# A change to a kernel

A Trainium2 kernel in Tile. Each change is traced through the code before it is run; then its result is given, and at the end why.

## The inputs

From the reference program:

~~~python
D_MODEL = 1024
BATCH = 1
SEQ = 512
DEPTH = 1
HEAD_DIM = 64
Q_BLOCK = 128
A_HEADS = 4
A_PATTERNS = ((128, 1), (512, 4), (2048, 16))
A_GROUPS = 3
A_WIDTH = A_HEADS * HEAD_DIM
B_HEADS = 4
B_WIDTH = B_HEADS * HEAD_DIM
IDX_HEADS = 4
IDX_DIM = 64
TOPK_MAX = 256
C_HEADS = 4
C_WIDTH = C_HEADS * HEAD_DIM
C_LORA_W = 32
C_LORA_A = 32
C_LORA_G = 64
C_LORA_V = 16
C_IN = 3 * C_WIDTH + C_LORA_W + C_LORA_A + C_LORA_G
C_GN_EPS = 64e-5
D_HEADS = 4
D_INNER = D_HEADS * HEAD_DIM
D_GROUPS = 2
D_STATE = 64
D_CONV = 4
D_CHUNK = 128
D_XBC = D_INNER + 2 * D_GROUPS * D_STATE
D_NORM_EPS = 1e-5
N_BRANCH = 4
BRANCH_WIDTH = 256
N_EXPERT_GROUPS = 4
EXPERTS_PER_GROUP = 8
N_EXPERTS = N_EXPERT_GROUPS * EXPERTS_PER_GROUP
TOP_K_EXPERTS = 2
D_EXPERT = 512
MOE_BLOCK = 128
LN_EPS = 1e-5
DEEPNORM_ALPHA = (2 * DEPTH) ** 0.25
DEEPNORM_BETA = (8 * DEPTH) ** -0.25
IN_WIDTH = sum(size for _, size in IN_SEGMENTS)
_first_inputs = first_inputs
_narrow_inputs = first_inputs
def setup_inputs(seed=0):
    out = dict(first_inputs(seed))
    for name, value in second_inputs(seed + 1).items():
        if name != "x":
            out[name + "_2"] = value
    return out
def setup_inputs(seed=0):
    import zlib
    import numpy as np
    out = dict(_drawn_inputs(seed))
    spreads = {}
    factors = {'ctx_2': 8.0,
     'c_ctx_2': 5.579,
     'b_ada_2': 8.0,
     'g_attn_2': 8.0,
     'w_in_2': 3.884,
     'g_qa_2': 8.0,
     'w_uq_2': 8.0,
     'g_kva_2': 8.0,
     'w_ukv_2': 6.491,
     'g_mla_q_2': 8.0,
     'g_mla_k_2': 8.0,
     'g_na_q_2': 8.0,
     'g_na_k_2': 8.0,
     'rpb_2': 8.0,
     'w_mla_o_2': 6.539,
     'w_na_o_2': 4.628,
     'w_out_2': 3.965,
     'g_mlp_2': 6.758}
    for name, (base, spread) in spreads.items():
        noise = np.random.default_rng([zlib.crc32(name.encode()), seed]).standard_normal(out[name].shape)
        drawn = base * np.exp(spread * noise) if base else spread * noise
        out[name] = jnp.asarray(drawn.astype(out[name].dtype))
    for name, factor in factors.items():
        out[name] = (out[name] * factor).astype(out[name].dtype)
    return out
~~~

## The kernel

This version passes the check below. Parts that the changes do not touch are left out, as marked.

~~~python
import math
from contextlib import ExitStack
import numpy as np
import concourse.bass as bass
import concourse.tile as tile
from concourse import mybir
F32 = mybir.dt.float32
F32R = mybir.dt.float32r
I32 = mybir.dt.int32
U32 = mybir.dt.uint32
AF = mybir.ActivationFunctionType
OP = mybir.AluOpType
AX = mybir.AxisListType
D = 1024
T = 512
# ... lines 16 to 22 left out
    P = 128
# ... lines 24 to 130 left out
def run(g):
    try:
        while True:
            next(g)
    except StopIteration as e:
        return e.value
def weave(main, fill, k):
    owed = 0.0
    while True:
        try:
            next(main)
        except StopIteration as e:
            return e.value
        owed += k
        while owed >= 1:
            owed -= 1
            next(fill, None)
        yield
# ... lines 149 to 160 left out
class Kernel:
    def __init__(self, tc, A, es):
        self.tc, self.nc, self.A, self.es = tc, tc.nc, A, es
# ... lines 164 to 173 left out
        self.ps_bufs = bufs
        self.pp = es.enter_context(self.tc.tile_pool(name=self.nm("ps"), bufs=1, space=bass.MemoryType.PSUM))
    def nm(self, s):
        self.uid += 1
        return f"{s}_{self.uid}"
    def ps(self, tag="mm", shape=(128, 512)):
        b = self.ps_bufs[tag]
        return self.pp.tile(list(shape), F32, name=self.nm("p" + tag), tag=tag, bufs=b)
    def mm(self, out, lhsT, rhs, start, stop):
        self.nc.tensor.matmul(out, lhsT, rhs, start=start, stop=stop)
    def load_w(self, src2d, n0, n, kc=None, k0=0):
        if kc is None:
            kc = src2d.shape[0] // 128
        raw = self.wp.tile([128, kc, n], F32, name=self.nm("wr"), tag="wr", bufs=self.wr_bufs)
# ... lines 188 to 190 left out
        kc, n = raw.shape[1], raw.shape[2]
        hi = self.wp.tile([128, kc, n], F32R, name=self.nm("wh"), tag="wh", bufs=self.wh_bufs)
        lo = self.wp.tile([128, kc, n], F32R, name=self.nm("wl"), tag="wl", bufs=self.wh_bufs)
# ... lines 194 to 199 left out
    def weights(self, src2d, n0, n, kc=None, k0=0):
# ... lines 201 to 221 left out
    def t512(self, dt=F32, shape=(128, 512)):
        return self.tpool.tile(list(shape), dt, name=self.nm("t"), tag="t512", bufs=self.t_bufs)
    def t1024(self, shape=(128, 1024), dt=F32):
        return self.tpool.tile(list(shape), dt, name=self.nm("t"), tag="t1024", bufs=self.t2_bufs)
    def small(self, shape, dt=F32, bufs=6):
        w = int(np.prod(shape[1:]))
        tag = "s8" if w <= 8 else "s32" if w <= 32 else "s128"
        return self.tpool.tile(list(shape), dt, name=self.nm("s"), tag=tag, bufs={"s8": 24, "s32": 12, "s128": 6}[tag])
    def block1_load(self, bp):
        nc, A = self.nc, self.A
# ... lines 232 to 235 left out
        pv = bp.tile([128, w], F32, name="pv")
        nc.sync.dma_start(pv, A["pv1"])
        self.pv, o = {}, 0
# ... lines 239 to 242 left out
        nc, A = self.nc, self.A
# ... lines 244 to 260 left out
        nc, pv, b = self.nc, self.pv, self.b
        V, S = nc.vector, nc.scalar
# ... lines 263 to 292 left out
        nc, pv, b = self.nc, self.pv, self.b
        V, S = nc.vector, nc.scalar
        cs = slice(128 * p, 128 * p + 128)
        col = lambda n: pv[n][:, p:p + 1]
        t512 = self.t512
        ch = lambda t: t.rearrange("p (c l) -> p c l", l=64)
        pu = self.ps("at")
# ... lines 300 to 302 left out
        pa = self.ps("at")
# ... lines 304 to 315 left out
        wr = t512()
        V.tensor_sub(ch(wr), ch(cum)[:, :, 63:64].to_broadcast([128, 8, 64]), ch(cum))
        Wr = t512()
        S.activation(Wr, wr, AF.Exp, scale=-EM05)
# ... lines 320 to 324 left out
        pn = self.ps("at")
# ... lines 326 to 334 left out
        V.scalar_tensor_tensor(km, km, 1.0, k, op0=OP.add, op1=OP.mult)
# ... lines 336 to 347 left out
        V.scalar_tensor_tensor(rkk, r, col("rk"), km, op0=OP.mult, op1=OP.mult)
        pb = self.ps("at")
# ... lines 350 to 355 left out
        p864 = lambda: ch(self.ps("at"))
# ... lines 357 to 369 left out
                p_ = self.ps("at").rearrange("p (c x) -> p c x", x=128)
# ... lines 371 to 412 left out
            p_ = self.ps("at").rearrange("p (c x) -> p c x", x=128)
# ... lines 414 to 419 left out
        Q = t864()
# ... lines 421 to 423 left out
        V.tensor_tensor(PT, PT, prod(M1, BWn), op=OP.add)
        ph = p864()
# ... lines 426 to 439 left out
        py = p864()
# ... lines 441 to 448 left out
        pm = self.ps("at")
# ... lines 450 to 453 left out
        pvr = self.ps("at")
        self.mm(pvr, b["blk1"], sq, True, True)
        rs = t512()
        S.activation(rs, pvr, AF.Sqrt, scale=1.0 / 64, bias=self.eps[64e-5])
# ... lines 458 to 461 left out
        pg2 = self.ps("at")
        self.mm(pg2, lw[64:128, cs], act[64:128], True, True)
        V.tensor_tensor(Y, Y, pg2, op=OP.mult)
        ob(p, Y)
    def branch_d(self, ob):
        nc, pv, b = self.nc, self.pv, self.b
        V, S = nc.vector, nc.scalar
        t512 = self.t512
# ... lines 470 to 479 left out
        V.tensor_tensor(e[R], u[R], e[R], op=OP.min)
        S.activation(e[R], e[R], AF.Exp)
        V.tensor_scalar(q[R], e[R], 1.0, None, op0=OP.add)
        S.activation(dt[R], q[R], AF.Ln)
        V.tensor_scalar(q[R], q[R], 1.0, None, op0=OP.subtract)
        z = t512()
        V.tensor_scalar(z[R], q[R], 0.0, None, op0=OP.is_equal)
# ... lines 487 to 491 left out
        V.scalar_tensor_tensor(dt[R], u[R], 0.0, q[R], op0=OP.max, op1=OP.add)
# ... lines 493 to 496 left out
        V.tensor_scalar(u[R], dt[R], al[R], None, op0=OP.mult)
# ... lines 498 to 505 left out
        pt = self.ps("tr")
# ... lines 507 to 557 left out
            p = self.ps("at")
# ... lines 559 to 567 left out
            p = self.ps("at")
# ... lines 569 to 580 left out
            p = self.ps("at")
# ... lines 582 to 607 left out
            p, po = self.ps("at"), self.ps("at")
# ... lines 609 to 621 left out
            pm = self.ps("at")
# ... lines 623 to 638 left out
        per = 4 // kt
# ... lines 640 to 656 left out
        V, S = nc.vector, nc.scalar
# ... lines 658 to 690 left out
                    ps = self.ps("at").rearrange("p (a x) -> p a x", a=2)[:, :, :nk]
# ... lines 692 to 699 left out
                po = self.ps("at").rearrange("p (a x) -> p a x", a=4)
# ... lines 701 to 713 left out
        lo = self.t512()
        V.tensor_tensor(lo[R], NM[0][R], NM[1][R], op=OP.min)
        V.tensor_tensor(lo[R], lo[R], NM[2][R], op=OP.min)
# ... lines 717 to 728 left out
                ps = self.ps("at")
# ... lines 730 to 736 left out
        V, S = nc.vector, nc.scalar
# ... lines 738 to 744 left out
        raw = self.wp.tile([128, 8, 132], F32, name=self.nm("wr"), tag="wr", bufs=self.wr_bufs)
# ... lines 746 to 782 left out
                    ps = self.ps("at")
# ... lines 784 to 802 left out
                ps = self.ps("at")
# ... lines 804 to 813 left out
            po = self.ps("at").rearrange("p (a x) -> p a x", a=4)
# ... lines 815 to 833 left out
        V = nc.vector
# ... lines 835 to 849 left out
        V, S = self.nc.vector, self.nc.scalar
# ... lines 851 to 855 left out
        rs, nm = self.small([128, 1]), self.small([128, 1])
# ... lines 857 to 859 left out
        V.tensor_scalar(out, x, rs, nm, op0=OP.mult, op1=OP.add)
        V.tensor_mul(out, out, g)
        V.tensor_add(out, out, b)
    def out_ln1(self, mh, ml, x1d, x1):
        nc, A = self.nc, self.A
        V = nc.vector
        xs = [self.t1024() for _ in range(4)]
        for t in range(4):
            nc.sync.dma_start(xs[t], A["x"][0, t * 128:(t + 1) * 128, :])
        for jj in range(4):
            w = self.weights(A["w_out"][0], 256 * jj, 256)
            for t in range(0, 4, 2):
                p = self.ps().rearrange("p (a x) -> p a x", a=2)
                for i in range(2):
                    self.form_a(p[:, i], (mh, ml), range(8), slice(128 * (t + i), 128 * (t + i) + 128), w, 0, 256)
                    cs = slice(256 * jj, 256 * jj + 256)
                    V.scalar_tensor_tensor(xs[t + i][:, cs], xs[t + i][:, cs], ALPHA, p[:, i], op0=OP.mult, op1=OP.add)
        g = self.t1024()
        nc.sync.dma_start(g, ap_of(A["ln1_g"], 0, [[0, 128], [1, D]]))
        b = self.t1024()
        nc.sync.dma_start(b, ap_of(A["ln1_b"], 0, [[0, 128], [1, D]]))
# ... lines 881 to 887 stand in the diff
        iota = self.c["iota"]
        wr = tl([128, 8, 36], "rw")
        nc.sync.dma_start(wr[:, :, 0:4], A["r_group"][0].rearrange("(c p) n -> p c n", p=128))
        nc.sync.dma_start(wr[:, :, 4:36], A["r_expert"][0].rearrange("(c p) n -> p c n", p=128))
        br = tl([128, 36], "rb")
# ... lines 893 to 895 left out
        pl = self.ps("at").rearrange("p (a x) -> p a x", a=4)
        for t in range(4):
            xt = tl([128, 8, 128], f"x1t{t % 2}")
            for k in range(0, 8, 4):
                pt = self.ps("tr")
# ... lines 901 to 941 left out
        V.tensor_tensor(r4, r4, den.to_broadcast([128, 4, 2]), op=OP.mult)
# ... lines 943 to 950 left out
        pf = self.ps("at").rearrange("p (a x) -> p a x", a=4)
# ... lines 952 to 955 left out
        pc = self.ps("at")
# ... lines 957 to 966 left out
        V.tensor_scalar(nov, cnt, 64.0, None, op0=OP.is_gt)
        V.tensor_scalar(dv, pos, 64.0, None, op0=OP.is_ge)
# ... lines 969 to 979 left out
        V.tensor_scalar(isov, dv, 1.0, None, op0=OP.min)
        V.scalar_tensor_tensor(so, so, 31.0, dv, op0=OP.add, op1=OP.add)
        V.tensor_sub(so, so, ek)
        V.tensor_tensor(so, so, isov, op=OP.mult)
# ... lines 984 to 991 left out
        V.tensor_scalar(ge, dd, 0.0, None, op0=OP.is_ge)
        V.scalar_tensor_tensor(oc, dd, 1.0, ge, op0=OP.is_le, op1=OP.mult)
        V.tensor_tensor(dd, dd, oc, op=OP.mult)
        par, s128 = tl([128, 4, 2], "par"), tl([128, 4, 2], "s128")
        V.tensor_reduce(par, dd, axis=AX.X, op=OP.add)
        V.scalar_tensor_tensor(s128, par, 64.0, pm, op0=OP.mult, op1=OP.add)
# ... lines 998 to 1014 left out
        pt, po = self.ps("at"), self.ps("at")
        n = 0
        for t in range(4):
            for k in range(2):
                e1, e2 = tl([128, 128], f"e1{n % 2}"), tl([128, 64], f"e2{n % 2}")
                V.tensor_scalar(e1, iota, s128[:, t, k:k + 1], None, op0=OP.is_equal)
                V.tensor_scalar(e2, iota[:, 0:64], pm[:, t, k:k + 1], None, op0=OP.is_equal)
                self.mm(pt[:, 0:32], e1, oc[:, n].rearrange("p a c -> p (a c)"), n == 0, n == 7)
# ... lines 1023 to 1029 stand in the diff
            V.scalar_tensor_tensor(f[:, 1], f[:, 1], -1.0, z, op0=OP.add, op1=OP.add)
# ... lines 1031 to 1037 stand in the diff
        V.tensor_tensor(b2, bc(ov), bi, op=OP.is_gt)
        V.tensor_mul(b1, b1, b2)
        V.tensor_tensor(b1, b1, bc(iota[:, 0:32]), op=OP.mult)
        fe = tl([1, 17], "fe")
        V.tensor_reduce(fe[:, 0:16], b1, axis=AX.X, op=OP.add)
# ... lines 1043 to 1061 stand in the diff
                    self.tp(p[:, 128 * i:128 * i + rows], xg[:rows, 128 * (k + i):128 * (k + i) + 128])
                S.copy(xt[:, k:k + 4, :rows], p.rearrange("p (a x) -> p a x", a=4)[:, :, :rows])
            pgu = []
            for name in ("e_gate", "e_up"):
                p = self.ps()
                for h in range(2):
                    w = [wtile(name, e, h) for e in es_]
                    for k in range(4):
# ... lines 1070 to 1075 stand in the diff
            V.tensor_tensor(s[:rows], s[:rows], pgu[1][:rows], op=OP.mult)
            ht = mp.tile([128, 4, 128], F32, name=self.nm("ht"), tag="s2", bufs=4)
            p = self.ps("tr")
            for i in range(4):
                self.tp(p[:, 128 * i:128 * i + rows], s[:rows, 128 * i:128 * i + 128])
            S.copy(ht[:, :, :rows], p.rearrange("p (a x) -> p a x", a=4)[:, :, :rows])
            py = [self.ps("at") for _ in range(2)]
            for h in range(2):
                w = [wtile("e_down", e, h) for e in es_]
                for f in range(2):
                    for half in range(2):
                        for i in range(n):
# ... lines 1088 to 1104 stand in the diff
        nb = nc.values_load(ie[0:1, 16:17], min_val=0, max_val=16)
        with tc.For_i(0, nb, 1) as b:
            er = mp.tile([1, 1], I32, name="er", tag="er", bufs=1)
            nc.sync.dma_start(er, eid[:, bass.ds(b, 1)])
# ... lines 1109 to 1130 stand in the diff
                y = tl(D)
# ... lines 1132 to 1137 stand in the diff
        pv = gp.tile([128, 2, w], F32, name="pv2")
        nc.sync.dma_start(pv, A["pv2"].rearrange("l p w -> p l w"))
# ... lines 1140 to 1151 left out
    def ada(self, l):
        nc, A = self.nc, self.A
        V, S = nc.vector, nc.scalar
        wa = A["w_ada_2"][l]
        cv = self.cvec.rearrange("p (k v) -> p k v", v=2)
        for part in (1, 0, 2, 4, 3, 5):
# ... lines 1158 to 1173 left out
            else:
                pt = self.ps("tr")
# ... lines 1176 to 1185 left out
            yield
    def rstd(self, shape, ss, n, eps=1e-6):
        r = self.small(shape)
# ... lines 1189 to 1194 stand in the diff
        xn = []
        for x in xs:
            y, ss = self.t1024(), self.small([128, 1])
            S.activation(y, x, AF.Square, accum_out=ss)
            r = self.rstd([128, 1], ss, D)
            V.tensor_scalar(y, x, r, None, op0=OP.mult)
            xn.append(y)
# ... lines 1202 to 1209 stand in the diff
            p = p[:, 0:128 * nt]
            S.activation(hi[-1][:, k % 2], p, AF.Identity, scale=a[:, k:k + 1], bias=sh[:, k:k + 1])
# ... lines 1212 to 1217 stand in the diff
        n = len(kcs)
# ... lines 1219 to 1228 left out
    def lora(self, l, col, nch, gain, h, nt):
        V, S = self.nc.vector, self.nc.scalar
        N = 128 * nt
# ... lines 1232 to 1239 stand in the diff
                s_ = self.t512()[:, 0:N]
                S.activation(s_, p, AF.Square)
# ... lines 1242 to 1247 stand in the diff
                self.mm(pr[:, t:t + 1], sq[i][:, 128 * t:128 * t + 128], self.c["ones"][:, 0:1], i == 0, i == nch - 1)
        r = self.rstd([128, nt], pr[:, 0:nt], 128 * nch)
        return (hi, lo), r
    def heads_t(self, src, gain, dst, lo, hi, per):
        for i in range(lo, hi, per):
            pt = self.ps("tr")
# ... lines 1254 to 1259 left out
    def mla_qkv(self, l, h, nt, ctx, want_q):
        nc, A, V, S = self.nc, self.A, self.nc.vector, self.nc.scalar
        pv = self.pv2[l]
# ... lines 1263 to 1273 left out
        def rope(dst, src, tab, k, n):
# ... lines 1275 to 1282 left out
                                sw(sg)[:, :, :, i].to_broadcast([128, n, 2, 8]), op=OP.mult)
# ... lines 1284 to 1290 stand in the diff
                for t in range(nt):
# ... lines 1292 to 1298 stand in the diff
                V.reduce_sum(ss, hv(sq), axis=AX.X)
                r = self.rstd([128, 8], ss, 96)
                V.tensor_tensor(hv(mq[t]), hv(mq[t]), r[:, :, None].to_broadcast([128, 8, 96]), op=OP.mult)
                qr = hv(mq[t])[:, :, 64:96]
# ... lines 1303 to 1309 stand in the diff
            p = self.ps("tr")
            self.fa(p[:, 0:32], h, t, wr, 0, 32)
            k_ = self.small([128, 1, 32])
# ... lines 1313 to 1322 stand in the diff
                self.fa(p, ck, t, w, 512 * half, 512, range(2))
                pv4 = p.rearrange("p (h x) -> p h x", h=4)
                S.activation(hv(kn)[:, 4 * half:4 * half + 4, 0:64], pv4[:, :, 0:64], AF.Copy, scale=rk[:, t:t + 1])
                S.activation(Vt[t][:, 256 * half:256 * half + 256].rearrange("p (h x) -> p h x", h=4), pv4[:, :, 64:128],
# ... lines 1327 to 1335 left out
            k2 = self.small([128, 1, 32])
# ... lines 1337 to 1343 stand in the diff
        pv = self.pv2[l]
        N = 128 * nt
        out = []
        for s, g in ((0, "nq"), (1, "nk")):
# ... lines 1348 to 1354 stand in the diff
                    p = self.ps()[:, 0:256]
                    self.fa(p, h, t, w, 0, 256)
                    sq, ss = self.t512()[:, 0:256], self.small([128, 4])
                    S.activation(sq, p, AF.Square)
                    v4 = lambda a: a.rearrange("p (h x) -> p h x", h=4)
                    V.reduce_sum(ss, v4(sq), axis=AX.X)
                    r = self.rstd([128, 4], ss, 64)
                    xn = self.t512()[:, 0:256]
# ... lines 1363 to 1368 stand in the diff
            w = self.weights(self.w2in[l], 3104 + 1024 + 256 * jj, 256)
            for t in range(nt):
# ... lines 1371 to 1381 stand in the diff
                for i in range(n):
                    self.tp(p[:, 128 * i:128 * i + 128], P[:, 128 * (j + i):128 * (j + i) + 128])
# ... lines 1384 to 1392 left out
    def softmax_rows(self, P, src, m, scale):
        V, S = self.nc.vector, self.nc.scalar
        l = self.small([128, 1])
        V.tensor_scalar(m, m, -scale, None, op0=OP.mult)
        S.activation(P, src, AF.Exp, scale=scale, bias=m, accum_out=l)
        V.reciprocal(l, l)
        V.tensor_scalar(P, P, l, None, op0=OP.mult)
# ... lines 1400 to 1428 stand in the diff
        y = [self.t1024((128, 2, T)) for _ in range(2)]
        for pr in range(4):
            bias = []
            for i in range(2):
                b = self.t1024((128, 4, 256))
                nc.sync.dma_start(b, A["bias2"][l, 2 * pr + i])
                bias.append(b)
            for t in range(4):
                Ps = []
# ... lines 1438 to 1444 stand in the diff
                    P, m = self.t512(), self.small([128, 1])
                    V.scalar_tensor_tensor(P[:, 0:256], p[:, 0:256], 0.125, bias[i][:, t], op0=OP.mult, op1=OP.add)
                    S.activation(P[:, 256:512], p[:, 256:512], AF.Copy, scale=0.125)
                    V.reduce_max(m, P, axis=AX.X)
                    self.softmax_rows(P, P, m, 1.0)
                    Ps.append(P)
                vt = {0: Vt[0:2], 1: Vs[0:2], 2: Vs[1:3], 3: Vt[2:4]}[t] + Vc
# ... lines 1452 to 1468 stand in the diff
                    self.softmax_rows(P[:, 0:nk], p[:, 0:nk], m, 0.125)
                    Ps.append(P)
# ... lines 1471 to 1476 stand in the diff
        for t in tiles:
            hi.append(self.t1024(t.shape, F32R))
            lo.append(self.t1024(t.shape, F32R))
            self.split(hi[-1], lo[-1], t)
        return hi, lo
    def gate_rows(self, l, which, v):
# ... lines 1483 to 1498 stand in the diff
                wy = self.weights(wo[b], 256 * jj, 256)
                for i in range(2):
                    sg = self.t512()[:, 0:N]
                    S.activation(sg, self.fb(wg, 128 * i, h, nt), AF.Sigmoid)
                    p = self.fb(wy, 128 * i, Y[b], nt, range(4))
                    V.tensor_tensor(sg, sg, p, op=OP.mult)
                    if b == 0:
                        acc[i] = sg
# ... lines 1507 to 1512 stand in the diff
            cs = slice(256 * jj, 256 * jj + 256)
            for t in range(nt):
                p = self.ps()[:, 0:256]
                self.fa(p, (mh, ml), t, w, 0, 256)
# ... lines 1517 to 1522 stand in the diff
        N = 128 * nt
        acc = [self.t1024() for _ in range(nt)]
        for kb in range(4):
# ... lines 1526 to 1539 stand in the diff
                for t in range(nt):
                    p = self.ps()[:, 0:256]
                    self.fa(p, (hh, hl), t, w, 0, 256)
                    if kb == 0:
# ... lines 1544 to 1549 stand in the diff
            V.tensor_add(xs[t], xs[t], acc[t])
    def context(self, kvd):
        nc, A = self.nc, self.A
        xs = [self.t1024() for _ in range(2)]
        for t in range(2):
# ... lines 1555 to 1588 stand in the diff
            NKc.append(k_)
# ... lines 1590 to 1612 stand in the diff
    nc = tc.nc
    with ExitStack() as es:
        k = Kernel(tc, A, es)
        gp = es.enter_context(tc.tile_pool(name="gp", bufs=1))
        k.block2_load(gp)
        k.w2in = A["w_in_2"]
        x1d = tc.dram_tile([T, D], F32, name="x1d")
        x2d = tc.dram_tile([T, D], F32, name="x2d")
        yd = tc.dram_tile([2 * T, D], F32, name="yd")
        rt = tc.dram_tile([T, 2], F32, name="rt")
        gd = [[tc.dram_tile([128, T], F32, name=f"gd{n}_{j}") for j in range(8)] for n in range(4)]
        kvd = k.kv_dram()
        with ExitStack() as ph:
            k.psum(ph, mm=3, tr=2, at=3)
            k.wr_bufs, k.wh_bufs, k.t_bufs, k.t2_bufs = 3, 2, 28, 11
            k.wp = ph.enter_context(tc.tile_pool(name="wp1", bufs=1))
            k.tpool = ph.enter_context(tc.tile_pool(name="tp1", bufs=1))
            k.bp = ph.enter_context(tc.tile_pool(name="bp1", bufs=1))
            with tc.tile_pool(name="xp1", bufs=1) as xp:
# ... lines 1632 to 1643 left out
            with tc.tile_pool(name="mp1", bufs=1) as mp:
                mh = mp.tile([128, 8, T], F32R, name="mh")
                ml = mp.tile([128, 8, T], F32R, name="ml")
                for j in range(8):
                    k.split(mh[:, j], ml[:, j], acc[j])
                x1 = [k.t1024() for _ in range(4)]
# ... lines 1650 to 1683 stand in the diff
# ... lines 1684 to 1705 left out
~~~

## The check

Each version is built for the chip and then run in the instruction-level simulator with its race detector on. The run must end, and the outputs must be finite and agree with the reference within bounds. A version can fail by a data race, a semaphore race, a deadlock, NaN or inf, wrong values, a read of memory that it has not written, or a refusal by the build. The simulator fills memory that was never written with NaN and refuses most reads of bytes that still belong to an earlier tile. Tile gives a tile its slot at its first write; tiles of one tag take their slots in the order in which the code first writes them, while other ready work may be reordered; a deadlock over slots is found when the kernel is built.

## Change 1, to the kernel above

~~~diff
--- before.py
+++ after.py
@@ -881,7 +881,7 @@
         for t in range(4):
             self.layer_norm(xs[t], g, b, x1[t])
             nc.sync.dma_start(x1d[128 * t:128 * t + 128, :], x1[t])
-    def routing(self, rp, x1, rt):
+    def routing(self, rp, ip, x1, rt):
         nc, A = self.nc, self.A
         V, S = nc.vector, nc.scalar
         tl = lambda shape, name, dt=F32: rp.tile(list(shape), dt, name=name)
@@ -1023,7 +1023,7 @@
                 self.mm(po[0:64, 0:32], e2, oo[:, n].rearrange("p a c -> p (a c)"), n == 0, n == 7)
                 n += 1
         def table(p, rows, name):
-            f, i = tl([rows, 2, 16], name + "f"), tl([rows, 2, 16], name, I32)
+            f, i = tl([rows, 2, 16], name + "f"), ip.tile([rows, 2, 16], I32, name=name)
             V.tensor_copy(f, p[:rows, 0:32].rearrange("p (a c) -> p a c", a=2))
             z = tl([rows, 16], name + "z")
             V.tensor_scalar(z, f[:, 1], 0.0, 4096.0, op0=OP.is_equal, op1=OP.mult)
@@ -1031,7 +1031,7 @@
             V.tensor_copy(i, f)
             return i
         idx, io = table(pt, 128, "idx"), table(po, 64, "idxo")
-        b1, b2, ie = tl([1, 16, 32], "b1"), tl([1, 16, 32], "b2"), tl([1, 17], "ie", I32)
+        b1, b2, ie = tl([1, 16, 32], "b1"), tl([1, 16, 32], "b2"), ip.tile([1, 17], I32, name="ie")
         bc = lambda a: a[0:1, None, :].to_broadcast([1, 16, 32])
         bi = iota[0:1, 0:16, None].to_broadcast([1, 16, 32])
         V.tensor_tensor(b1, bc(ovs), bi, op=OP.is_le)
@@ -1043,19 +1043,19 @@
         V.tensor_copy(fe[:, 16:17], ov[0:1, 31:32])
         V.tensor_copy(ie, fe)
         return idx, io, ie
-    def experts(self, mp, idx, io, ie, x1d, yd):
-        nc, A, tc = self.nc, self.A, self.tc
+    def expert_ffn(self, mp, yd):
+        nc, A = self.nc, self.A
         V, S = nc.vector, nc.scalar
         W = {k: A[k][0] for k in ("e_gate", "e_up", "e_down")}
         def wtile(name, e, h):
             kc, n = (4, 512) if name != "e_down" else (2, 1024)
-            t = mp.tile([128, kc, n], F32, name=self.nm("we"), tag="we", bufs=self.we_bufs)
+            t = self.wp.tile([128, kc, n], F32, name=self.nm("we"), tag="wr", bufs=self.wr_bufs)
             src = W[name][e] if isinstance(e, int) else W[name][bass.ds(e, 1)].rearrange("a k n -> (a k) n")
             nc.sync.dma_start(t, src[h * kc * 128:(h + 1) * kc * 128, :].rearrange("(c p) n -> p c n", p=128))
             return t
         def ffn(xg, es_, rows, to):
             n = len(es_)
-            xt = mp.tile([128, 8, 128], F32, name=self.nm("xgt"), tag="x4", bufs=6)
+            xt = mp.tile([128, 8, 128], F32, name=self.nm("xgt"), tag="x4", bufs=4)
             for k in range(0, 8, 4):
                 p = self.ps("tr")
                 for i in range(4):
@@ -1070,6 +1070,7 @@
                         for i in range(n):
                             o = slice(64 * i, 64 * i + 64)
                             self.mm(p[o], xt[:, 4 * h + k, o], w[i][:, k], h == 0 and k == 0, h == 1 and k == 3)
+                    yield
                 pgu.append(p)
             s = mp.tile([128, 512], F32, name=self.nm("sg"), tag="s2", bufs=4)
             S.activation(s[:rows], pgu[0][:rows], AF.Silu)
@@ -1088,17 +1089,22 @@
                             o = slice(64 * i, 64 * i + 64)
                             self.mm(py[half][o], ht[:, 2 * h + f, o], w[i][:, f, 512 * half:512 * half + 512],
                                     h == 0 and f == 0, h == 1 and f == 1)
-            y = mp.tile([128, D], F32, name=self.nm("y"), tag="x4", bufs=6)
+                yield
+            y = mp.tile([128, D], F32, name=self.nm("y"), tag="x4", bufs=4)
             for half in range(2):
                 V.tensor_copy(y[:rows, 512 * half:512 * half + 512], py[half][:rows])
             nc.gpsimd.indirect_dma_start(out=yd, out_offset=bass.IndirectOffsetOnAxis(ap=to, axis=0),
                                          in_=y[:rows], in_offset=None, bounds_check=2 * T - 1, oob_is_err=False)
+        return ffn
+    def experts(self, mp, ffn, idx, x1d):
+        nc = self.nc
         for i in range(16):
-            xg = mp.tile([128, D], F32, name=self.nm("xg"), tag="x4", bufs=6)
+            xg = mp.tile([128, D], F32, name=self.nm("xg"), tag="x4", bufs=4)
             nc.gpsimd.indirect_dma_start(out=xg, out_offset=None, in_=x1d,
                                          in_offset=bass.IndirectOffsetOnAxis(ap=idx[:, 0, i:i + 1], axis=0))
-            ffn(xg, [2 * i, 2 * i + 1], 128, idx[:, 1, i:i + 1])
-            yield
+            yield from ffn(xg, [2 * i, 2 * i + 1], 128, idx[:, 1, i:i + 1])
+    def experts_rest(self, mp, ffn, io, ie, x1d):
+        nc, tc = self.nc, self.tc
         tab, eid = tc.dram_tile([64, 2, 16], I32, name="ovtab"), tc.dram_tile([1, 16], I32, name="oveid")
         nc.sync.dma_start(tab, io)
         nc.sync.dma_start(eid, ie[:, 0:16])
@@ -1109,22 +1115,22 @@
             ir = mp.tile([64, 2], I32, name="ir", tag="ir", bufs=1)
             nc.sync.dma_start(ir, tab[:, :, bass.ds(b, 1)].rearrange("p a b -> p (a b)"))
             ev = nc.values_load(er[0:1, 0:1], engines=(mybir.EngineType.SP,), min_val=0, max_val=31)
-            xg = mp.tile([64, D], F32, name=self.nm("xg"), tag="x4", bufs=6)
+            xg = mp.tile([64, D], F32, name=self.nm("xg"), tag="x4", bufs=4)
             nc.gpsimd.indirect_dma_start(out=xg, out_offset=None, in_=x1d,
                                          in_offset=bass.IndirectOffsetOnAxis(ap=ir[:, 0:1], axis=0))
-            ffn(xg, [ev], 64, ir[:, 1:2])
-    def combine(self, mp, rt, x1d, yd, x2):
+            run(ffn(xg, [ev], 64, ir[:, 1:2]))
+    def combine(self, mp, rt, x1d, yd, x2d):
         nc, A = self.nc, self.A
         V = nc.vector
-        tl = lambda w, dt=F32: mp.tile([128, w], dt, name=self.nm("cb"), tag="x4" if w == D else f"cb{w}", bufs=6 if w == D else 4)
-        g, b = tl(D), tl(D)
+        tl = lambda w, dt=F32: mp.tile([128, w], dt, name=self.nm("cb"), tag="x4" if w == D else f"cb{w}", bufs=4)
+        g, b = self.t1024(), self.t1024()
         nc.sync.dma_start(g, ap_of(A["ln2_g"], 0, [[0, 128], [1, D]]))
         nc.sync.dma_start(b, ap_of(A["ln2_b"], 0, [[0, 128], [1, D]]))
         for m in range(4):
             r4 = tl(2)
             perm = lambda t: t.rearrange("(r c) w -> c r w", r=8)[16 * m:16 * m + 16]
             nc.sync.dma_start(r4, perm(rt))
-            x = x2[m]
+            x = tl(D)
             nc.sync.dma_start(x, perm(x1d))
             V.tensor_scalar(x, x, ALPHA, None, op0=OP.mult)
             for k in range(2):
@@ -1132,6 +1138,7 @@
                 nc.sync.dma_start(y, perm(yd.rearrange("(t k) w -> t k w", k=2)[:, k]))
                 V.scalar_tensor_tensor(x, y, r4[:, k:k + 1], x, op0=OP.mult, op1=OP.add)
             self.layer_norm(x, g, b, x)
+            nc.sync.dma_start(x2d[128 * m:128 * m + 128, :], x)
     def block2_load(self, gp):
         nc, A = self.nc, self.A
         w = sum(n for _, n in _PV2)
@@ -1189,6 +1196,8 @@
         self.nc.scalar.activation(r, ss, AF.Sqrt, scale=1.0 / n, bias=self.eps[eps])
         self.nc.vector.reciprocal(r, r)
         return r
+    def t2(self, p, n, dt=F32):
+        return self.t512(dt, (p, 2, n)) if 2 * n <= 512 else self.t1024((p, 2, n), dt)
     def norm_mod(self, xs, a, sh):
         V, S = self.nc.vector, self.nc.scalar
         nt = len(xs)
@@ -1202,8 +1211,8 @@
         hi, lo = [], []
         for k in range(8):
             if k % 2 == 0:
-                hi.append(self.t1024((128, 2, 128 * nt), F32R))
-                lo.append(self.t1024((128, 2, 128 * nt), F32R))
+                hi.append(self.t2(128, 128 * nt, F32R))
+                lo.append(self.t2(128, 128 * nt, F32R))
             p = self.ps("tr")
             for t in range(nt):
                 self.tp(p[:, 128 * t:128 * t + 128], xn[t][:, 128 * k:128 * k + 128])
@@ -1212,6 +1221,8 @@
             h = self.t512()[:, 0:128 * nt]
             V.tensor_scalar(h, p, a[:, k:k + 1], sh[:, k:k + 1], op0=OP.mult, op1=OP.add)
             V.tensor_sub(lo[-1][:, k % 2], h, hi[-1][:, k % 2].bitcast(F32))
+            if k % 2:
+                yield
         return hi, lo
     def fb(self, w, c0, x, nt, kcs=range(8), m=128):
         p = self.ps()
@@ -1232,8 +1243,8 @@
         hi, lo, sq = [], [], []
         for jj in range(nch // 2):
             w = self.weights(self.w2in[l], col + 256 * jj, 256)
-            hi.append(self.t1024((128, 2, N), F32R))
-            lo.append(self.t1024((128, 2, N), F32R))
+            hi.append(self.t2(128, N, F32R))
+            lo.append(self.t2(128, N, F32R))
             for i in range(2):
                 p = self.fb(w, 128 * i, h, nt)
                 g = gain[:, 2 * jj + i:2 * jj + i + 1]
@@ -1242,6 +1253,7 @@
                 S.activation(hi[-1][:, i], p, AF.Copy, scale=g)
                 V.scalar_tensor_tensor(lo[-1][:, i], p, g, hi[-1][:, i].bitcast(F32), op0=OP.mult, op1=OP.subtract)
                 sq.append(s_)
+            yield
         pr = self.ps("tr")
         for t in range(nt):
             for i in range(nch):
@@ -1284,7 +1296,7 @@
             V.tensor_add(dst, a, b)
         Q = None
         if want_q:
-            cq, rq = self.lora(l, 2048, 6, pv["gqa"], h, nt)
+            cq, rq = yield from self.lora(l, 2048, 6, pv["gqa"], h, nt)
             mq = [self.t1024() for _ in range(nt)]
             for jj in range(3):
                 w = self.weights(A["w_uq_2"][l], 256 * jj, 256)
@@ -1292,7 +1304,8 @@
                     p = self.ps()
                     self.fa(p[:, 0:256], cq, t, w, 0, 256, range(6))
                     S.activation(mq[t][:, 256 * jj:256 * jj + 256], p[:, 0:256], AF.Copy, scale=rq[:, t:t + 1])
-            Q = [self.t1024((96, 2, 128 * nt)) for _ in range(4)]
+                yield
+            Q = [self.t2(96, 128 * nt) for _ in range(4)]
             for t in range(nt):
                 sq, ss = self.t1024(), self.small([128, 8])
                 S.activation(sq[:, 0:768], mq[t][:, 0:768], AF.Square)
@@ -1303,7 +1316,8 @@
                 rope(qr, qr, rope_tab(t, 0), 0, 8)
                 self.heads_t(lambda i: hv(mq[t])[:, i], pv["mq"][0:96],
                              lambda i: Q[i // 2][:, :, 128 * t:128 * t + 128], 0, 8, 2)
-        ck, rk = self.lora(l, 2816, 2, pv["gkva"], h, nt)
+                yield
+        ck, rk = yield from self.lora(l, 2816, 2, pv["gkva"], h, nt)
         wr = self.weights(self.w2in[l], 3072, 32)
         kr = []
         for t in range(nt):
@@ -1313,10 +1327,10 @@
             V.tensor_copy(k_[:, 0], p[:, 0:32])
             kr.append(k_)
         w = self.split_w(self.load_w(A["w_ukv_2"][l], 0, D))
-        K = [self.t1024((96, 1024 // (128 * nt), 128 * nt)) for _ in range(8 * 128 * nt // 1024)]
+        K = [self.t2(96, 128 * nt) for _ in range(4)]
         Vt = [self.t512() for _ in range(nt)]
-        per = 1024 // (128 * nt)
         for t in range(nt):
+            yield
             kn = self.t1024()
             for half in range(2):
                 p = self.ps()
@@ -1337,7 +1351,7 @@
             rope(k2, kr[t], rope_tab(t, 1), 1, 1)
             V.tensor_tensor(hv(kn)[:, :, 64:96], k2.to_broadcast([128, 8, 32]), r[:, :, None].to_broadcast([128, 8, 32]), op=OP.mult)
             self.heads_t(lambda i: hv(kn)[:, i], pv["mk"][0:96],
-                         lambda i: K[i // per][:, i % per:i % per + 2, 128 * t:128 * t + 128], 0, 8, 2)
+                         lambda i: K[i // 2][:, :, 128 * t:128 * t + 128], 0, 8, 2)
         return Q, K, Vt
     def na_qkv(self, l, h, nt, want_q):
         A, V, S = self.A, self.nc.vector, self.nc.scalar
@@ -1348,7 +1362,7 @@
             if s == 0 and not want_q:
                 out.append(None)
                 continue
-            tiles = [self.t1024((128, 2, N)) for _ in range(2)]
+            tiles = [self.t2(128, N) for _ in range(2)]
             for jj in range(2):
                 w = self.weights(self.w2in[l], 3104 + 512 * s + 256 * jj, 256)
                 for t in range(nt):
@@ -1363,6 +1377,7 @@
                     V.tensor_tensor(v4(xn), v4(p), r[:, :, None].to_broadcast([128, 4, 64]), op=OP.mult)
                     self.heads_t(lambda i: xn[:, 128 * i:128 * i + 128], pv[g],
                                  lambda i: tiles[jj][:, :, 128 * t:128 * t + 128], 0, 2, 2)
+                yield
             out.append(tiles)
         Vt = [self.t512() for _ in range(nt)]
         for jj in range(2):
@@ -1371,11 +1386,14 @@
                 p = self.ps()[:, 0:256]
                 self.fa(p, h, t, w, 0, 256)
                 S.copy(Vt[t][:, 256 * jj:256 * jj + 256], p)
+            yield
         return out[0], out[1], Vt
+    def score_bank(self):
+        return self.ps("s", (128, 1024)) if "s" in self.ps_bufs else self.ps("at")
     def pair_av(self, Ps, nkt, vals, out):
         PT = []
         for P in Ps:
-            pt = self.t1024((128, nkt, 128))
+            pt = (self.t512 if nkt <= 4 else self.t1024)(shape=(128, nkt, 128))
             for j in range(0, nkt, 4):
                 n = min(4, nkt - j)
                 p = self.ps("tr")
@@ -1400,29 +1418,29 @@
     def mla_attention(self, Q, keys, vals, nt):
         V, S = self.nc.vector, self.nc.scalar
         nk = sum(n for _, n in keys)
-        y = [self.t1024((128, 2, 128 * nt)) for _ in range(2)]
+        y = [self.t2(128, 128 * nt) for _ in range(2)]
         for pr in range(4):
             for t in range(nt):
                 Ps = []
                 for h in (2 * pr, 2 * pr + 1):
-                    p = self.ps("s", (128, 1024))
+                    p = self.score_bank()
                     o = 0
                     for tiles, n in keys:
-                        per = 1024 // n
                         k0 = 0
                         while k0 < n:
                             w = min(n - k0, 512 - o % 512)
                             self.mm(p[:, o:o + w], Q[h // 2][:, h % 2, 128 * t:128 * t + 128],
-                                    tiles[h // per][:, h % per, k0:k0 + w], True, True)
+                                    tiles[h // 2][:, h % 2, k0:k0 + w], True, True)
                             o += w
                             k0 += w
-                    P, m = self.t1024(), self.small([128, 1])
+                    P, m = (self.t512 if nk <= 512 else self.t1024)(), self.small([128, 1])
                     V.reduce_max(m, p[:, 0:nk], axis=AX.X)
                     self.softmax_rows(P[:, 0:nk], p[:, 0:nk], m, 96 ** -0.5)
                     Ps.append(P)
                 po = self.ps()[:, 0:128]
                 self.pair_av(Ps, nk // 128, lambda j, i: vals[j][:, 128 * pr + 64 * i:128 * pr + 64 * i + 64], po)
                 S.copy(y[pr // 2][:, pr % 2, 128 * t:128 * t + 128], po)
+                yield
         return y
     def na_attention(self, l, Q, K, Vt, Vs, Kc, Vc):
         nc, A, V, S = self.nc, self.A, self.nc.vector, self.nc.scalar
@@ -1438,7 +1456,7 @@
                 w0 = _WSTART[t]
                 for i in range(2):
                     hs = slice(64 * i, 64 * i + 64)
-                    p = self.ps("s", (128, 1024))
+                    p = self.score_bank()
                     q = Q[pr // 2][hs, pr % 2, 128 * t:128 * t + 128]
                     self.mm(p[:, 0:256], q, K[pr // 2][hs, pr % 2, w0:w0 + 256], True, True)
                     self.mm(p[:, 256:512], q, Kc[pr // 2][hs, pr % 2, :], True, True)
@@ -1452,17 +1470,18 @@
                 po = self.ps()[:, 0:128]
                 self.pair_av(Ps, 4, lambda j, i: vt[j][:, 128 * pr + 64 * i:128 * pr + 64 * i + 64], po)
                 S.copy(y[pr // 2][:, pr % 2, 128 * t:128 * t + 128], po)
+                yield
         return y
     def na_dense(self, Q, K, Vt, nt):
         V, S = self.nc.vector, self.nc.scalar
         nk = 128 * nt
-        y = [self.t1024((128, 2, nk)) for _ in range(2)]
+        y = [self.t2(128, nk) for _ in range(2)]
         for pr in range(4):
             for t in range(nt):
                 Ps = []
                 for i in range(2):
                     hs = slice(64 * i, 64 * i + 64)
-                    p = self.ps("s", (128, 1024))
+                    p = self.score_bank()
                     self.mm(p[:, 0:nk], Q[pr // 2][hs, pr % 2, 128 * t:128 * t + 128], K[pr // 2][hs, pr % 2, :], True, True)
                     P, m = self.t512(), self.small([128, 1])
                     V.reduce_max(m, p[:, 0:nk], axis=AX.X)
@@ -1471,6 +1490,7 @@
                 po = self.ps()[:, 0:128]
                 self.pair_av(Ps, nt, lambda j, i: Vt[j][:, 128 * pr + 64 * i:128 * pr + 64 * i + 64], po)
                 S.copy(y[pr // 2][:, pr % 2, 128 * t:128 * t + 128], po)
+                yield
         return y
     def split_tiles(self, tiles):
         hi, lo = [], []
@@ -1483,16 +1503,20 @@
         g = self.t1024()
         self.nc.sync.dma_start(g, ap_of(self.gtd[l, which, v], 0, [[0, 128], [1, D]]))
         return g
-    def merge2(self, l, h, ys, xs, v):
+    def load_x(self, xd):
+        xs = [self.t1024() for _ in range(4)]
+        for t in range(4):
+            self.nc.sync.dma_start(xs[t], xd[128 * t:128 * t + 128, :])
+        return xs
+    def merge2(self, l, h, ys, nt, get_x, v):
         A, V, S = self.A, self.nc.vector, self.nc.scalar
-        nt = len(xs)
         N = 128 * nt
         Y = [self.split_tiles(y) for y in ys]
         wo = (A["w_mla_o_2"][l], A["w_na_o_2"][l])
         mh, ml = [], []
         for jj in range(4):
-            mh.append(self.t1024((128, 2, N), F32R))
-            ml.append(self.t1024((128, 2, N), F32R))
+            mh.append(self.t2(128, N, F32R))
+            ml.append(self.t2(128, N, F32R))
             acc = [None, None]
             for b in range(2):
                 wg = self.weights(self.w2in[l], D * b + 256 * jj, 256)
@@ -1507,6 +1531,8 @@
                     else:
                         V.tensor_add(sg, sg, acc[i])
                         self.split(mh[-1][:, i], ml[-1][:, i], sg)
+                yield
+        xs = get_x()
         gt = self.gate_rows(l, 0, v)
         for jj in range(4):
             w = self.weights(A["w_out_2"][l], 256 * jj, 256)
@@ -1517,6 +1543,8 @@
                 u = self.t512()[:, 0:256]
                 V.tensor_tensor(u, p, gt[:, cs], op=OP.mult)
                 V.tensor_add(xs[t][:, cs], xs[t][:, cs], u)
+            yield
+        return xs
     def mlp(self, l, h, xs, v):
         A, V, S = self.A, self.nc.vector, self.nc.scalar
         nt = len(xs)
@@ -1526,14 +1554,15 @@
             hh, hl = [], []
             for jj in range(4):
                 w = self.weights(A["w_ff1_2"][l], D * kb + 256 * jj, 256)
-                hh.append(self.t1024((128, 2, N), F32R))
-                hl.append(self.t1024((128, 2, N), F32R))
+                hh.append(self.t2(128, N, F32R))
+                hl.append(self.t2(128, N, F32R))
                 for i in range(2):
                     p = self.fb(w, 128 * i, h, nt)
                     r = self.t512()[:, 0:N]
                     S.activation(r, p, AF.Relu)
                     V.tensor_mul(r, r, r)
                     self.split(hh[-1][:, i], hl[-1][:, i], r)
+                yield
             for jj in range(4):
                 w = self.weights(A["w_ff2_2"][l], 256 * jj, 256, kc=8, k0=D * kb)
                 cs = slice(256 * jj, 256 * jj + 256)
@@ -1544,6 +1573,7 @@
                         S.copy(acc[t][:, cs], p)
                     else:
                         V.tensor_tensor(acc[t][:, cs], acc[t][:, cs], p, op=OP.add)
+                yield
         gt = self.gate_rows(l, 1, v)
         for t in range(nt):
             V.tensor_mul(acc[t], acc[t], gt)
@@ -1555,34 +1585,38 @@
             nc.sync.dma_start(xs[t], A["ctx_2"][0, 128 * t:128 * t + 128, :])
         for l in range(2):
             m = self.modc[:, l, 1]
-            h = self.norm_mod(xs, m[:, 0], m[:, 1])
-            Q, K, Vt = self.mla_qkv(l, h, 2, True, l == 0)
-            nq, nk, nv = self.na_qkv(l, h, 2, l == 0)
+            h = yield from self.norm_mod(xs, m[:, 0], m[:, 1])
+            Q, K, Vt = yield from self.mla_qkv(l, h, 2, True, l == 0)
+            for i in range(4):
+                nc.gpsimd.dma_start(kvd[l]["K"][i], K[i].rearrange("p a x -> p (a x)"))
             for i in range(2):
-                nc.sync.dma_start(kvd[l]["K"][i], K[i].rearrange("p a x -> p (a x)"))
-                nc.sync.dma_start(kvd[l]["V"][i], Vt[i])
-                nc.sync.dma_start(kvd[l]["NK"][i], nk[i].rearrange("p a x -> p (a x)"))
-                nc.sync.dma_start(kvd[l]["NV"][i], nv[i])
+                nc.gpsimd.dma_start(kvd[l]["V"][i], Vt[i])
             if l == 0:
-                ym = self.mla_attention(Q, [(K, 256)], Vt, 2)
-                yn = self.na_dense(nq, nk, nv, 2)
-                self.merge2(l, h, (ym, yn), xs, 1)
-                h2 = self.norm_mod(xs, m[:, 2], m[:, 3])
-                self.mlp(l, h2, xs, 1)
-    def layer2(self, l, xs, kvd):
+                ym = yield from self.mla_attention(Q, [(K, 256)], Vt, 2)
+            nq, nk, nv = yield from self.na_qkv(l, h, 2, l == 0)
+            for i in range(2):
+                nc.gpsimd.dma_start(kvd[l]["NK"][i], nk[i].rearrange("p a x -> p (a x)"))
+                nc.gpsimd.dma_start(kvd[l]["NV"][i], nv[i])
+            if l == 0:
+                yn = yield from self.na_dense(nq, nk, nv, 2)
+                yield from self.merge2(l, h, (ym, yn), 2, lambda: xs, 1)
+                h2 = yield from self.norm_mod(xs, m[:, 2], m[:, 3])
+                yield from self.mlp(l, h2, xs, 1)
+    def layer2(self, l, xs, xd, kvd):
         nc = self.nc
         m = self.modc[:, l, 0]
-        h = self.norm_mod(xs, m[:, 0], m[:, 1])
-        Q, K, Vt = self.mla_qkv(l, h, 4, False, True)
+        h = yield from self.norm_mod(xs, m[:, 0], m[:, 1])
+        Q, K, Vt = yield from self.mla_qkv(l, h, 4, False, True)
         Kc, Vc, NKc, NVc = [], [], [], []
-        for i in range(2):
-            k_ = self.t1024((96, 4, 256))
+        for i in range(4):
+            k_ = self.t512(shape=(96, 2, 256))
             nc.sync.dma_start(k_.rearrange("p a x -> p (a x)"), kvd[l]["K"][i])
             Kc.append(k_)
+        for i in range(2):
             v_ = self.t512()
             nc.sync.dma_start(v_, kvd[l]["V"][i])
             Vc.append(v_)
-        ym = self.mla_attention(Q, [(Kc, 256), (K, 512)], Vc + Vt, 4)
+        ym = yield from self.mla_attention(Q, [(Kc, 256), (K, 512)], Vc + Vt, 4)
         for i in range(2):
             k_ = self.t512(shape=(128, 2, 256))
             nc.sync.dma_start(k_.rearrange("p a x -> p (a x)"), kvd[l]["NK"][i])
@@ -1590,23 +1624,24 @@
             v_ = self.t512()
             nc.sync.dma_start(v_, kvd[l]["NV"][i])
             NVc.append(v_)
-        nq, nk, nv = self.na_qkv(l, h, 4, True)
+        nq, nk, nv = yield from self.na_qkv(l, h, 4, True)
         vs = []
         for i in range(3):
             v_ = self.t512()
             nc.sync.dma_start(v_[0:64], nv[i][64:128])
             nc.sync.dma_start(v_[64:128], nv[i + 1][0:64])
             vs.append(v_)
-        yn = self.na_attention(l, nq, nk, nv, vs, NKc, NVc)
-        self.merge2(l, h, (ym, yn), xs, 0)
-        h2 = self.norm_mod(xs, m[:, 2], m[:, 3])
-        self.mlp(l, h2, xs, 0)
+        yn = yield from self.na_attention(l, nq, nk, nv, vs, NKc, NVc)
+        xs = yield from self.merge2(l, h, (ym, yn), 4, lambda: self.load_x(xd), 0)
+        h2 = yield from self.norm_mod(xs, m[:, 2], m[:, 3])
+        yield from self.mlp(l, h2, xs, 0)
+        return xs
     def kv_dram(self):
         out = []
         for l in range(2):
             d = {}
-            for k, p, w in (("K", 96, 1024), ("V", 128, 512), ("NK", 128, 512), ("NV", 128, 512)):
-                d[k] = [self.tc.dram_tile([p, w], F32, name=f"kv{k}{l}{i}") for i in range(2)]
+            for k, p, w in (("K", 96, 4), ("V", 128, 2), ("NK", 128, 2), ("NV", 128, 2)):
+                d[k] = [self.tc.dram_tile([p, 512], F32, name=f"kv{k}{l}{i}") for i in range(w)]
             out.append(d)
         return out
 def build(tc, A, out):
@@ -1650,34 +1685,39 @@
                 k.out_ln1(mh, ml, x1d, x1)
         with ExitStack() as ph:
             k.psum(ph, mm=3, tr=2, at=3)
-            k.tpool = ph.enter_context(tc.tile_pool(name="tpe", bufs=1))
-            rp = ph.enter_context(tc.tile_pool(name="rp", bufs=1))
+            ip = ph.enter_context(tc.tile_pool(name="ip", bufs=1))
             mp = ph.enter_context(tc.tile_pool(name="mpe", bufs=1))
-            k.we_bufs = 10
-            x1 = [rp.tile([128, D], F32, name=f"x1_{t}") for t in range(4)]
-            for t in range(4):
-                nc.sync.dma_start(x1[t], x1d[128 * t:128 * t + 128, :])
-            idx, io, ie = k.routing(rp, x1, rt)
-            for _ in k.experts(mp, idx, io, ie, x1d, yd):
-                pass
-            x2 = [mp.tile([128, D], F32, name=f"x2_{t}") for t in range(4)]
-            k.combine(mp, rt, x1d, yd, x2)
-            for t in range(4):
-                nc.sync.dma_start(x2d[128 * t:128 * t + 128, :], x2[t])
+            k.wr_bufs, k.wh_bufs, k.t_bufs, k.t2_bufs = 7, 2, 27, 6
+            k.wp = ph.enter_context(tc.tile_pool(name="wpe", bufs=1))
+            with ExitStack() as rs:
+                k.tpool = rs.enter_context(tc.tile_pool(name="tpr", bufs=1))
+                rp = rs.enter_context(tc.tile_pool(name="rp", bufs=1))
+                x1 = [rp.tile([128, D], F32, name=f"x1_{t}") for t in range(4)]
+                for t in range(4):
+                    nc.sync.dma_start(x1[t], x1d[128 * t:128 * t + 128, :])
+                idx, io, ie = k.routing(rp, ip, x1, rt)
+            with ExitStack() as rs:
+                k.tpool = rs.enter_context(tc.tile_pool(name="tpc", bufs=1))
+                ffn = k.expert_ffn(mp, yd)
+                ctx = k.context(kvd)
+                run(weave(k.experts(mp, ffn, idx, x1d), ctx, 1.25))
+                run(ctx)
+                k.experts_rest(mp, ffn, io, ie, x1d)
+                k.combine(mp, rt, x1d, yd, x2d)
         with ExitStack() as ph:
             k.psum(ph, mm=2, tr=2, s=2)
             rp = ph.enter_context(tc.tile_pool(name="rope", bufs=1))
             k.rope = rp.tile([128, 4, 2, 32], F32, name="rope")
             nc.sync.dma_start(k.rope, A["rope"])
-            k.wr_bufs, k.wh_bufs, k.t_bufs, k.t2_bufs = 3, 2, 13, 28
+            k.wr_bufs, k.wh_bufs, k.t_bufs, k.t2_bufs = 3, 2, 18, 26
             k.wp = ph.enter_context(tc.tile_pool(name="wp2", bufs=1))
             k.tpool = ph.enter_context(tc.tile_pool(name="tp2", bufs=1))
-            k.context(kvd)
-            xs = [k.t1024() for _ in range(4)]
-            for t in range(4):
-                nc.sync.dma_start(xs[t], x2d[128 * t:128 * t + 128, :])
+            xs = k.load_x(x2d)
             for l in range(2):
-                k.layer2(l, xs, kvd)
+                xs = run(k.layer2(l, xs, x2d, kvd))
+                if l == 0:
+                    for t in range(4):
+                        nc.gpsimd.dma_start(x2d[128 * t:128 * t + 128, :], xs[t])
             o = out[0].rearrange("(r c) w -> c r w", r=8)
             for t in range(4):
                 nc.sync.dma_start(o[16 * t:16 * t + 16], xs[t])
~~~

### Trace

1. The hunks, in order.
 - `routing`: gains `ip`; `idx`, `idxo` and `ie` move to pool `ip`.
 - `expert_ffn`: split from `experts`; expert weights move from `we` (10 slots) to `wp` tag `wr`; `x4` goes 6 to 4; yields are added.
 - `experts`, `experts_rest`: `yield from`, and `run(ffn(...))` inside the `For_i`.
 - `combine`: `g`, `b` become `t1024`, `x` comes from `x4`; it stores to `x2d`.
 - `t2`: new helper, `t512` when `2 * n <= 512`, otherwise `t1024`.
 - `norm_mod`, `lora`, `mla_qkv`, `na_qkv`, `na_dense`, `merge2`, `mlp`: tiles go through `t2`; yields. K is indexed by `h // 2`.
 - `score_bank`: tag `s` if present, else `at`. `pair_av` picks `t512` for `nkt <= 4`.
 - `load_x`; `merge2` takes `nt, get_x`.
 - `context`: stores on the GpSimd queue, with attention moved between the projections. `layer2`: reloads x, four Kc tiles.
 - `kv_dram`: K becomes four `[96, 512]` tiles.
 - `build`: context runs woven with the experts, at `t_bufs, t2_bufs = 27, 6`; the last phase has 18 and 26.

2. Routing tables. `V.tensor_copy(i, f)` and `V.tensor_copy(ie, fe)` still write these tiles in full before the gathers read them. `ip` is opened outside `rs`, so it outlives `rp`. Closed by `ip = ph.enter_context(...)`.

3. Slots of `wr`, 7 of them. Expert tiles are 4*512*4 = 8192 bytes or 2*1024*4 = 8192; context tiles such as `w_ukv_2` with kc = 2, n = 1024 are also 8192. In `ffn` each h loads two tiles and its matmuls are emitted before the `yield`, so none is owed a read across a yield. At most two expert tiles plus context raws are live. Seven suffices.

4. PSUM in the woven phase: `mm=3, tr=2, at=3`, 8 banks. Can the experts hold banks the context needs? `pgu` holds two `mm` banks across yields; the context's `p = self.ps()` needs one at a time and its evacuation does not wait on an expert. `py` holds two `at`; `score_bank()` takes the third, read by `softmax_rows` before the next head asks. `tr` banks do not survive a yield on either side; `pr` in `lora` is drained by `rstd` first. A group kept open across a yield shares its bank only with the group of the pair's other expert, which lies in other quadrants, so no other group's `first_mm` clears its bits. Closes.

5. Score indices. Context: nk = 256, which fits the 512-wide `at`. Last phase: keys 256 then 512; o = 0 w = 256, o = 256 w = min(512, 256) = 256, o = 512 w = 256. No matmul crosses a bank. `tiles[h // 2][:, h % 2]` matches four tiles of two heads, and `kvd[l]["K"]` has four `[96, 512]` entries, matching `(96, 2, 256)`. Closes.

6. `t512` in the context (27 slots), nt = 2, so `t2(128, 256)` has 2*256 = 512 and takes `t512`. h is 4 hi + 4 lo = 8. In `lora` with nch = 6: 3 hi, 3 lo, 6 sq, total 20. In `mla_attention`: 8 + Q 4 + K 4 + Vt 2 + y 2 = 20, plus P 2 and PT 2 = 24. In `na_dense`: 8 + ym 2 + nq, nk, nv 6 + y 2 = 18, plus 4. On the printed lines all are at or below 27.

7. `t1024` in the context (6 slots). `xs = [self.t1024() for _ in range(2)]` is 2, live for all of layer 0 because `lambda: xs` returns the same tiles to `merge2`, which adds into them.
 - `norm_mod`: xn adds 2, total 4.
 - `mla_qkv`: mq 2 and sq 1, total 5; later kn with xs.
 - `mlp`: acc 2 and gt 1, total 5.
 These fit.
 What does `merge2` take? `Y = [self.split_tiles(y) for y in ys]`. That helper's loop is unaltered:
 `hi.append(self.t1024(t.shape, F32R))`
 `lo.append(self.t1024(t.shape, F32R))`
 It does not go through `t2`. Although ym and yn tiles are now `(128, 2, 256)` in `t512`, each split still takes the `t1024` tag. Two branches, two tiles, hi and lo: 8 tiles. With xs the demand is 10 against 6 slots.

8. Can some of the ten be released early? The reads are `p = self.fb(wy, 128 * i, Y[b], nt, range(4))` inside `for b in range(2)` inside `for jj in range(4)`. Filling in tag order, xs takes 2 and Y[0] takes 4, so all 6 are held. The seventh, Y[1]'s first hi, needs a release.
 - xs: released only after its later reads in `merge2`, `norm_mod` and `mlp`, all of which depend on this merge.
 - Y[0]: last read at jj = 3, b = 0.
 Could the scheduler reorder the four b = 0 passes ahead of b = 1? Each pass writes its weights into tags `wh` and `wl`, with 2 slots each, first written in code order: wg(0,0), wy(0,0), wg(0,1), wy(0,1), wg(1,0), and so on. wy(0,1) is read only by matmuls on Y[1], so it keeps its slot until Y[1] exists. The later passes need wg(1,0), wy(1,0) and onward, and two tiles at once for some passes; only one slot circulates. wg(1,0) may enter it, and wy(1,0) would need its slot after wg(1,0) is consumed, and wg(1,1) next, whose wy(1,1) also waits on Y[1]. wg(1,1) can be consumed, but wy(1,1) then sits in the last slot unread. Pass jj = 2 gets no weight slot, so jj = 3, b = 0 cannot run and Y[0] is never released. The cycle is Y[1] slot → Y[0] last read → weight slots → matmuls on Y[1].

9. Does another phase escape? In the last phase `t2_bufs` is 26: h 8, ym and yn 4, Y 8 give 20 before the m tiles. Y and h remain while mh and ml fill 8 more: h 8 + Y 8 + m 8 = 24, with ym and yn free once split. The x tiles come only after `get_x()`, when h and Y may go. That fits. Only the woven phase is short.

10. Space. Last phase: wr 24576 + wh, wl 32768 + t512 36864 + t1024 106496 + small at most 768 + 1536 + 3072 + rope 1024 = 207104 bytes. The Trainium skill's SBUF page gives about 208 KiB usable, leaving about 5,700 for `gp` and whatever else is opened before the phases, mostly left out. The same sum before the change is 205056, so growth is 2048. The woven phase: 57344 + 32768 + 55296 + 24576 + 5376 + x4 16384 + s2 8192 = 199936 plus small tiles, which is smaller. No refusal follows from the printed lines.

11. `k.rope` is now assigned after the context has been traced. Whether `rope_tab` with `ctx` True reads it lies in omitted lines; the verdict does not rest on it.

12. DRAM order. `x2d` is read by `load_x` in layer 0, overwritten by GpSimd-queue stores after it, and read again in layer 1. Tile tracks these accesses and waits on completion semaphores. Closes.

13. Weighing. The `split_tiles` demand of 10 against 6 slots holds on every schedule, and the weight ring shuts the only way round it. The unseen `gp` bytes and `rope_tab` are mere possibilities. The forecast is a slot deadlock found at build, in the context's `merge2` of layer 0.

Verdict before the run: it deadlocks (chance of passing: 4 in 100).

### Result

The version deadlocked.

~~~text
DeadlockException: Deadlock detected!
Tile t_1598_9620 (needed by I-9622, InstTensorCopy from kernel.py::203) is waiting for a slot of tag 't1024' of pool 'tpc' (bufs=6); all of that tag's slots are held by t_1036_7289, t_1037_7290, t_1594_9612, t_1595_9613, t_1596_9616, t_1597_9617.
Tile wh_1633_9840 (needed by I-9842, InstTensorCopy from kernel.py::195) is waiting for a slot of tag 'wh' of pool 'wpe' (bufs=2); all of that tag's slots are held by wh_1619_9738, wh_1622_9744.
Tile we_1660_10047 (needed by I-10048, InstDMACopy from kernel.py::1054) is waiting for a slot of tag 'wr' of pool 'wpe' (bufs=7); all of that tag's slots are held by we_1645_9933, we_1646_9935, we_1659_10045, wr_1632_9838, wr_1635_9844, wr_1647_9945, wr_1650_9951.
If the tiles on a line above must be live at the same time, raise bufs= for their tag or give some of them another tag.
  line 1742, in kernel: with tile.TileContext(nc) as tc:
~~~

## Trying a fix

Steps 7 and 8 found it: `t_1598_9620` is Y[1]'s first hi tile; `t_1036_7289`, `t_1037_7290` are xs and `t_1594_9612` to `t_1597_9617` Y[0], filling `bufs=6`. The `wh` and `wr` lines follow. `split_tiles` must size by `t2`, sparing SBUF that more `t1024` slots would cost.

~~~diff
--- before.py
+++ after.py
@@ -1496,6 +1496,6 @@
         hi, lo = [], []
         for t in tiles:
-            hi.append(self.t1024(t.shape, F32R))
-            lo.append(self.t1024(t.shape, F32R))
+            hi.append(self.t2(128, t.shape[2], F32R))
+            lo.append(self.t2(128, t.shape[2], F32R))
             self.split(hi[-1], lo[-1], t)
         return hi, lo
~~~

In the context the eight split tiles move to `t512`, so `t1024` peaks at 5 of 6. The new peak of `t512` is at jj = 3, b = 1 of `merge2`: h 8, Y 8, mh and ml 8, two gated sums and one `sg`, 27 of 27. It fits exactly, with no pool grown; a left-out temporary in `fb` or `split` would break it. At nt = 4 nothing changes. A fault behind the deadlock remains possible. Chance of passing: 84 in 100.

The patched version passed the check.

The run confirms the retagging and that 27 `t512` slots suffice; the patched version was not run on a chip. The try's peak of 27 is counted too high, for by jj = 3, b = 1 the four tiles of Y[0] have had their last read. By the printed lines `merge2` holds at most 24: at jj = 3, b = 0, h 8, Y 8, six `mh` and `ml` tiles (the last two are not yet written) and two gated sums. So it does not fit exactly, and one left-out temporary would not break it. The patch cures the fault for the check and gives up nothing of the change. At nt = 4, `t2` still picks `t1024`. The peak of 5 `t1024` slots is counted from printed lines alone and no run measured it. The printed lines show no other place to mend.

## Why change 1 failed

The rule, from the check's text and the message: a tile waits for a slot of its tag, and tiles of a tag are first written in code order. Before the change `k.context(kvd)` ran in a phase with 28 `t1024` slots, so the unedited lines of `split_tiles` had room there. The change took that room away and moved their neighbours to `t512`.

On a chip. The build stops while the instructions are being ordered, so no program exists and nothing reaches a chip.

The trace in hindsight. The forecast was right. Steps 7 and 8 decided it: 2 + 8 = 10 against 6.

Step 8 is false in the weight ring: "only one slot circulates", "wg(1,0) may enter it", "wg(1,1) can be consumed" and "wy(1,1) then sits in the last slot unread". Its conclusion that jj = 2 gets no weight slot is true, but jj = 1 already gets none. Both slots were held, and wh_1633, likely the `wg` of jj = 1, b = 0, was already waiting. `wg` of jj = 0, b = 1 is likely held because its i = 1 matmuls take an `mm` bank after the i = 0 `wy` bank, which needs Y[1].

Step 3's count fits the code; the three `we` tiles held come from the stall.

Step 11 rested on left-out lines and step 10 left out `gp`; the patched version settles both doubts for the check, since it keeps those lines and passed.

To carry over. When a phase is moved under a smaller `bufs` and its tiles are retagged through a helper, list every allocation left on the old tag, unedited helpers such as `split_tiles` included, and add up the tiles live together against the new count.
